# A change to a kernel

A Trainium2 kernel in Tile. Each change is traced through the code before it is run; then its result is given, and at the end why.

## The inputs

From the reference program:

~~~python
D_MODEL = 1024
BATCH = 1
SEQ = 512
DEPTH = 1
HEAD_DIM = 64
RWKV_HEADS = 8
RWKV_WIDTH = RWKV_HEADS * HEAD_DIM
ATT_Q_HEADS = 8
ATT_KV_HEADS = 2
ATT_GROUP = ATT_Q_HEADS // ATT_KV_HEADS
ATT_WIDTH = ATT_Q_HEADS * HEAD_DIM
KV_WIDTH = ATT_KV_HEADS * HEAD_DIM
WINDOW = 128
BLOCK = 128
DECAY_LORA = 32
ICLR_LORA = 32
GATE_LORA = 96
D_FF = 2816
N_BRANCH = 2
RMS_EPS = 1e-6
GN_EPS = 64e-5
RWKV_COLS = 3 * RWKV_WIDTH + DECAY_LORA + ICLR_LORA + GATE_LORA
ATT_COLS = ATT_WIDTH + 2 * KV_WIDTH
GATE_COLS = N_BRANCH * D_MODEL
IN_COLS = RWKV_COLS + ATT_COLS + GATE_COLS
kernel_name = "rwkv7_swa_sink_macaron_hybrid"
_first_inputs = setup_inputs
_narrow_inputs = setup_inputs
~~~

The reference program's inputs, by name, type and shape:

~~~text
x: float32 [1, 512, 1024]
ffn1_norm: float32 [1, 1024]
ffn1_w_gate: float32 [1, 1024, 2816]
ffn1_w_up: float32 [1, 1024, 2816]
ffn1_w_down: float32 [1, 2816, 1024]
mix_norm: float32 [1, 1024]
w_in: float32 [1, 1024, 4512]
rwkv_mu: float32 [1, 1696]
rwkv_w0: float32 [1, 512]
rwkv_w_lora_up: float32 [1, 32, 512]
rwkv_a0: float32 [1, 512]
rwkv_a_lora_up: float32 [1, 32, 512]
rwkv_g_lora_up: float32 [1, 96, 512]
rwkv_k_k: float32 [1, 512]
rwkv_k_a: float32 [1, 512]
rwkv_r_k: float32 [1, 8, 64]
rwkv_ln_w: float32 [1, 512]
rwkv_ln_b: float32 [1, 512]
attn_q_norm: float32 [1, 64]
attn_k_norm: float32 [1, 64]
attn_sinks: float32 [1, 8]
w_branch_rwkv: float32 [1, 512, 1024]
w_branch_attn: float32 [1, 512, 1024]
w_out: float32 [1, 1024, 1024]
ffn2_norm: float32 [1, 1024]
ffn2_w_gate: float32 [1, 1024, 2816]
ffn2_w_up: float32 [1, 1024, 2816]
ffn2_w_down: float32 [1, 2816, 1024]
final_norm: float32 [1, 1024]
~~~

## The kernel

This version passes the check below. Parts that the changes do not touch are left out, as marked.

~~~python
from contextlib import ExitStack, contextmanager
import concourse.bass as bass
import concourse.tile as tile
from concourse import mybir
from concourse._compat import with_exitstack
from concourse.masks import make_identity
F32 = mybir.dt.float32
F32R = mybir.dt.float32r
U8 = mybir.dt.uint8
AF = mybir.ActivationFunctionType
ALU = mybir.AluOpType
AX = mybir.AxisListType
P = 128
T = 512
RW = 512
D = 1024
KT = D // P
DFF = 2816
FT = DFF // P
GROUPS = ((0, 8), (8, 8), (16, 6))
PAIRS = (set(range(4, 22, 2)), set(range(0, 22, 2)))
SUMS = (1, 0, 1, 1)
HT = T // 2
EARLY = 8
SSQ = (0, 0, 1, 0, 1, 0, 1, 0)
FLUSH = {3: 0}
HD = 64
C = 64
NCH = T // C
NB = T // P
DECAY = 0.6065306597126334
RMS_EPS = 1e-6
GN_EPS = 64e-5
NEG = -1.0e30
PITCH = 4 * (16 * C + 16)
TINY = 1.0e-24
COL_R, COL_K, COL_V, COL_L = 0, 512, 1024, 1536
COL_Q, COL_AK, COL_AV, COL_GR, COL_GA = 1696, 2208, 2336, 2464, 3488
WU = 512
WB = {"a": (3, 3, 3), "b": (3, 3, 3)}
JOBS = ("k0 r0 v0 k1 r1 v1 K V q0 k2 r2 v2 q1 k3 r3 v3 q2 q3 "
        + " ".join([f"g{c}" for c in range(16)] + [f"b{c}" for c in range(8)])).split()
RATIO = 0.5
LUMP = 1280.0
XS = (1, 3, 5, 7)
LATE = 6
GEV = 0
AHEAD = 4
LOE = (1,)
WSUM = 1200.0
HOP = 900.0
class InOrder:
    def __init__(self, tc, engine):
        self.tc, self.engine = tc, engine
    def __getattr__(self, name):
        f = getattr(self.engine, name)
        return lambda *a, **k: self.tc.keep_in_program_order(f(*a, **k))
class Counted:
    def __init__(self, pe):
        self.pe, self.clock = pe, 0.0
    def matmul(self, out, lhsT, rhs, **k):
        self.pe.matmul(out, lhsT=lhsT, rhs=rhs, **k)
        self.clock += 4 * max(_free(lhsT) / 2, _free(rhs)) / 2.4
    def transpose(self, out, in_, ident):
        self.pe.transpose(out, in_, ident)
        self.clock += 2 * _free(in_) / 2.4
def interleave(lanes, pe, dense):
    ready = [0.0] * len(lanes)
    live = list(range(len(lanes)))
# ... lines 70 to 76 left out
        before = pe.clock
# ... lines 78 to 86 left out
def _free(a):
    n = 1
    for d in a.shape[1:]:
        n *= d
    return n
# ... lines 92 to 103 left out
):
    nc = tc.nc
    v, s, g, pe, dma = nc.vector, nc.scalar, nc.gpsimd, nc.tensor, nc.sync
    ALLP = slice(0, P)
    const = ctx.enter_context(tc.tile_pool(name="const", bufs=1))
    big = ctx.enter_context(tc.tile_pool(name="big", bufs=1))
    wpool = ctx.enter_context(tc.tile_pool(name="wpool", bufs=4))
    gp = ctx.enter_context(tc.tile_pool(name="gp", bufs=1))
    dram = ctx.enter_context(tc.tile_pool(name="dram", bufs=1, space=bass.MemoryType.DRAM))
    cur = {}
    ps = ctx.enter_context(tc.tile_pool(name="ps", bufs=4, space=bass.MemoryType.PSUM))
    def debug(name, ap):
        if dbg is not None and name in dbg:
            dma.dma_start(out=dbg[name], in_=ap)
    BUFS = {"g": 10, "w": 10, "t": 4, "hl": 4, "sm": 2, "fs": 2, "pt": 2, "AR": 3, "UV": 2, "GT": 2, "X": 2, "Zq": 2, "GI": 2,
            "bv": 2, "qn": 2, "S": 3, "tb": 2, "gt": 1, "xt": 3, "th": 4, "tl": 4, "rq": 2, "rd": 2, "Z": 2, "YT": 2, "W": 2, "h": 16, "wx": 6, "mg": 16, "o": 2}
    def slot(tag="g", shape=(P, T), dtype=F32, name=None):
        pool = gp if tag in ("g", "t", "hl", "sm", "fs", "gt") else cur["x" if tag in ("xt", "th", "tl", "wx") else "p"]
        return pool.tile(list(shape), dtype, tag=tag, name=name or tag, bufs=BUFS.get(tag, 1))
    @contextmanager
    def phase(name, which="p"):
        with tc.tile_pool(name=name, bufs=1) as p_:
            cur[which] = p_
            yield
    def psmm(st="a"):
        return ps.tile([P, T], F32, tag="mm" + st, name="mm", bufs=1)
    def pssm(st="a"):
        return ps.tile([P, T], F32, tag="sm" + st, name="sm", bufs=3)
    def load_raw(src, nk, nc_, st):
        raw = wpool.tile([P, WU], F32, tag="wr" + st, name="wr", bufs=WB[st][0])
        dma.dma_start(out=raw[:, :nk * nc_].rearrange("p (k c) -> p k c", c=nc_), in_=src)
        return raw
    def split_w(raw, nk, nc_, st, e=None):
        n = nk * nc_
        nb = WB[st]
        hi = wpool.tile([P, WU], F32R, tag="wh" + st, name="wh", bufs=nb[1])
        lo = wpool.tile([P, WU], F32R, tag="wl" + st, name="wl", bufs=nb[2])
        s.copy(out=hi[:, :n], in_=raw[:, :n])
        (e or v).tensor_tensor(out=lo[:, :n], in0=raw[:, :n], in1=hi[:, :n].bitcast(F32), op=ALU.subtract)
        return (hi[:, :n].rearrange("p (k c) -> p k c", c=nc_),
                lo[:, :n].rearrange("p (k c) -> p k c", c=nc_))
    def load_cols(w, c0, ncols, k0=0, k1=KT, st="a", raws=None, e=None):
        r = []
        view = None if raws else w.rearrange("(k p) c -> p k c", p=P)
        step = WU // ncols
        for k in range(k0, k1, step):
            n = min(step, k1 - k)
            raw = raws.pop(0) if raws else load_raw(view[:, k:k + n, c0:c0 + ncols], n, ncols, st)
            hi, lo = split_w(raw, n, ncols, st, e)
            r += [(hi[:, i, :], lo[:, i, :]) for i in range(n)]
        return r
    def mm3(acc, lhs, rhs, first=True, last=True):
        n = len(lhs)
        for k in range(n):
            (ah, al), (bh, bl) = lhs[k], rhs[k]
            pe.matmul(acc, lhsT=ah, rhs=bh, start=(first and k == 0), stop=False)
            pe.matmul(acc, lhsT=ah, rhs=bl, start=False, stop=False)
            pe.matmul(acc, lhsT=al, rhs=bh, start=False, stop=(last and k == n - 1))
    def split(src, hi, lo):
        s.copy(out=hi, in_=src)
        v.tensor_tensor(out=lo, in0=src, in1=hi.bitcast(F32), op=ALU.subtract)
    ident = const.tile([P, P], F32, name="ident")
    make_identity(nc, ident)
    ones = const.tile([P, P], F32, name="ones")
# ... lines 168 to 172 left out
    bones = const.tile([P, P], F32R, name="bones")
    g.tensor_copy(out=bones, in_=bones_)
    eps_rms = const.tile([P, 1], F32, name="eps_rms")
    g.memset(eps_rms, RMS_EPS)
    ffn1 = phase("ffn1"), phase("ffn1x", "x")
    for p_ in ffn1:
# ... lines 179 to 181 left out
    dma.dma_start(out=fn1[0:KT, :], in_=ffn1_norm[0].rearrange("(n p) -> n p", p=P))
    xtok = []
    first = {}
    def load_x(j):
        t_ = slot("xt", (P, NB, 2 * P))
        dma.dma_start(out=t_, in_=xv[:, :, j * 2 * P:(j + 1) * 2 * P])
        xtok.append(t_)
    def load_first(which, w, u, st):
        view = w.rearrange("(k p) c -> p k c", p=P)
        first.setdefault(which, []).append(load_raw(view[:, 4 * u:4 * u + 4, 0:P], 4, P, st))
# ... lines 192 to 201 left out
    fn1c = const.tile([P, KT], F32, name="fn1c")
    v.tensor_copy(out=fn1c, in_=vps[:, 0:KT])
    xT = [slot("g", name="xT") for k in range(KT)]
    x1d = dram.tile([D, T], F32, name="x1d")
    xh = [big.tile([P, T], F32R, name=f"xh{k}") for k in range(KT)]
    xl = [big.tile([P, T], F32R, name=f"xl{k}") for k in range(KT)]
    xhl = list(zip(xh, xl))
    rs = big.tile([P, T], F32, name="rs")
    def gain_split(k, src, gcol):
        a = s.activation(xh[k], src, AF.Copy, scale=gcol)
        return a, v.scalar_tensor_tensor(out=xl[k], in0=src, scalar=gcol, in1=xh[k].bitcast(F32),
                                         op0=ALU.mult, op1=ALU.subtract)
    ssq_acc = {}
    def ssq_add(k, src, e=None):
        sq = slot("t")
        s.activation(sq, src, AF.Square)
        if k == 0:
            ssq_acc["t"] = sq
        else:
            o = slot("t")
            e = e or (v if k in (1, 3, 5, 7) else g)
            e.tensor_tensor(out=o, in0=ssq_acc["t"], in1=sq, op=ALU.add)
            ssq_acc["t"] = o
    def newton(var, y0, o, tag="t", add=None):
        t_ = slot(tag)
        s.activation(t_, y0, AF.Square)
        if add is None:
            v.tensor_tensor(out=t_, in0=var, in1=t_, op=ALU.mult)
        else:
            v.scalar_tensor_tensor(out=t_, in0=var, scalar=add, in1=t_, op0=ALU.add, op1=ALU.mult)
        v.scalar_tensor_tensor(out=o, in0=t_, scalar=-3.0, in1=y0, op0=ALU.add, op1=ALU.mult)
    def rs_finish():
        p_ = pssm()
        pe.matmul(p_, lhsT=ones, rhs=ssq_acc["t"], start=True, stop=True)
        var = slot("t")
        s.activation(var, p_, AF.Identity, scale=1.0 / D, bias=eps_rms)
        y0 = slot("t")
        s.activation(y0, var, AF.Abs_reciprocal_sqrt)
        m_ = slot("t")
        newton(var, y0, m_)
        v.tensor_scalar(out=rs, in0=m_, scalar1=-0.5, scalar2=None, op0=ALU.mult)
    pe, v, s = (InOrder(tc, e) for e in (nc.tensor, nc.vector, nc.scalar))
    pgu = [pssm("a"), pssm("b")]
    wgu = [[], []]
    def first_split(j):
        wgu[j] += load_cols(None, 0, P, 0, 4, st="ab"[j], raws=first["gu"[j]])
    def first_mm(k):
        for j in (0, 1):
            mm3(pgu[j], wgu[j][k:k + 1], xhl[k:k + 1], first=(k == 0), last=(k + 1 == KT))
    def keep(k, p_):
        if k in XS:
            s.copy(out=xT[k], in_=p_)
        else:
            v.tensor_copy(out=xT[k], in_=p_)
    kept = []
    for k in range(KT):
        p_ = (psmm if k % 4 < 2 else pssm)("ab"[k % 2])
# ... lines 259 to 272 left out
    for k, p_ in kept:
# ... lines 274 to 282 left out
    rs_finish()
    def block_sums(x0, x1, g0, g1):
        a_ = slot("xt", (P, 4, HT))
        t_ = slot("xt", (P, 4, HT))
        lo_, hi_ = slice(0, HT), slice(HT, T)
        v.tensor_tensor(out=a_[:, 0, :], in0=x0[:, hi_], in1=x0[:, lo_], op=ALU.subtract)
        v.tensor_tensor(out=a_[:, 1, :], in0=x1[:, hi_], in1=x1[:, lo_], op=ALU.subtract)
        s.activation(a_[:, 2, :], x0[:, hi_], AF.Copy, scale=g0)
        s.activation(t_[:, 0, :], a_[:, 0, :], AF.Copy, scale=g0)
        for i, (b0, b1) in enumerate(((x1[:, hi_], t_[:, 0, :]), (x1[:, hi_], a_[:, 2, :]), (a_[:, 1, :], t_[:, 0, :]))):
            v.scalar_tensor_tensor(out=t_[:, 1 + i, :], in0=b0, scalar=g1, in1=b1, op0=ALU.mult, op1=ALU.subtract)
        h_ = slot("th", (P, 4, HT), F32R)
        l_ = slot("tl", (P, 4, HT), F32R)
        split(t_, h_, l_)
        return h_, l_
    tb, late, s1tag = [], [], ["g"]
    def flush(n=0):
        while len(late) > n:
            tb.append(block_sums(*late.pop(0)))
    def ffn_pair(ws, f):
        def b_(c):
            if c < 4:
                flush()
                return [(tb[j][0][:, c, :], tb[j][1][:, c, :]) for j in range(KT // 2)]
            k, t_ = {4: (0, 0), 5: (1, 0), 6: (1, 1)}[c]
            return [tuple(z[2 * j + k][:, t_ * HT:(t_ + 1) * HT] for z in (xh, xl)) for j in range(KT // 2)]
        raw = []
        for st, w in zip("ab", ws):
            w = w.rearrange("(j k p) c -> p j k c", p=P, k=2)
            q = {}
            for m in (0, 1):
                for k in (0, 1):
                    c = slice((f + m) * P, (f + m + 1) * P)
                    if m == 0:
                        q[m, k] = load_raw(w[:, :, k, c], KT // 2, P, st)
                    else:
                        q[m, k] = slot("wx", (P, WU))
                        dma.dma_start(out=q[m, k].rearrange("p (k c) -> p k c", c=P), in_=w[:, :, k, c])
            raw.append(q)
        def tt(e, o, a, b, op=ALU.add):
            e.tensor_tensor(out=o, in0=a, in1=b, op=op)
        def prod(which, c):
            o = pssm("ab"[cnt[0] % 2])
            cnt[0] += 1
            for j in (0, 1):
                mm3(o[:, j * HT:(j + 1) * HT], parts(which(j), j), b_(c))
            return o
        def parts(r, j):
            h_, l_ = split_w(r, KT // 2, P, "ab"[j])
            return [(h_[:, k, :], l_[:, k, :]) for k in range(KT // 2)]
        cnt = [0]
        E = [(v, g)[n] for n in SUMS]
        s1 = slot(s1tag[0], name="s1")
        p_ = prod(lambda j: raw[j][0, 0], 4)
        s.copy(out=s1, in_=p_)
        p_ = prod(lambda j: raw[j][0, 1], 5)
        x0 = slot("xt", (P, 2, T))
        tt(v, x0[:, 0], s1, p_)
        S = [slot("wx", (P, WU)) for _ in (0, 1)]
        for j in (0, 1):
            tt(E[0], S[j], raw[j][1, 0], raw[j][1, 1])
        p5 = prod(lambda j: S[j], 0)
        for j in (0, 1):
            tt(E[1], S[j], S[j], raw[j][0, 0], ALU.subtract)
        p_ = prod(lambda j: S[j], 1)
        tt(v, s1, s1, p_)
        for j in (0, 1):
            tt(E[2], raw[j][1, 0], raw[j][0, 0], raw[j][1, 0], ALU.subtract)
        p_ = prod(lambda j: raw[j][1, 0], 2)
        x1 = slot("xt", (P, 2, T))
        tt(v, x1[:, 0], s1, p_)
        tt(v, s1, s1, p5)
        tt(v, x1[:, 1], x1[:, 0], p5)
        p_ = prod(lambda j: raw[j][1, 1], 3)
        tt(v, x1[:, 0], x1[:, 0], p_, ALU.subtract)
        for j in (0, 1):
            tt(E[3], S[j], raw[j][0, 1], S[j], ALU.subtract)
        p_ = prod(lambda j: S[j], 6)
        tt(v, x0[:, 1], s1, p_)
        return x0, x1
    def ffn_h(wg, wu, f0, nf, pairs, ahead=None):
        hh = []
        def act(gate, up):
            sg = slot("t")
            sv = sg if len(gate.shape) == 2 else sg.rearrange("p (a c) -> p a c", a=2)
            v.tensor_tensor(out=sv, in0=gate, in1=rs if len(gate.shape) == 2 else rs.rearrange("p (a c) -> p a c", a=2),
                            op=ALU.mult)
            s.activation(sg, sg, AF.Silu)
            v.tensor_tensor(out=sv, in0=sv, in1=up, op=ALU.mult)
            h_ = slot("h", dtype=F32R)
            l_ = slot("h", dtype=F32R)
            split(sg, h_, l_)
            hh.append((h_, l_))
        for f in range(f0, f0 + nf):
            if f in FLUSH:
                flush(FLUSH[f])
            if f in pairs:
                for x_ in ffn_pair((wg, wu), f):
                    x_ = x_.rearrange("p t (m c) -> p t m c", m=2)
                    act(x_[:, :, 0, :], x_[:, :, 1, :])
                continue
            if f - 1 in pairs:
                continue
            pw = ahead.pop(0) if ahead else None
            if not pw:
                pw = [load_cols(wg, f * P, P), load_cols(wu, f * P, P, st="b")]
            if isinstance(pw[0], list):
                w, pw = pw, [pssm(), pssm("b")]
                for j in (0, 1):
                    mm3(pw[j], w[j], xhl)
            act(*pw)
        return hh
    rsh = slot("g", name="rsh")
    v.tensor_scalar(out=rsh, in0=rs, scalar1=0.5, scalar2=None, op0=ALU.mult)
    late += [(xT[j], xT[j + 1], fn1c[:, j:j + 1], fn1c[:, j + 1:j + 2]) for j in range(0, KT, 2)]
    for hi_, (f0, nf) in enumerate(GROUPS):
        hh = ffn_h(ffn1_w_gate[0], ffn1_w_up[0], f0, nf, PAIRS[0], [pgu, nextw] if hi_ == 0 else None)
        if hi_ == 0:
            later.close()
            cen = const.tile([P, HD], F32, name="cen")
            for h in (0, 1):
                v.tensor_scalar(out=cen[h * HD:(h + 1) * HD, :], in0=ident[h * HD:(h + 1) * HD, h * HD:(h + 1) * HD],
                                scalar1=-1.0 / HD, scalar2=None, op0=ALU.add)
            gmask = const.tile([P, 6, C], F32, name="gmask")
            g.memset(gmask, 1.0)
            for h in (0, 1):
                sl = gmask[h * HD:(h + 1) * HD]
                for a_, op_ in ((0, ALU.is_gt), (1, ALU.is_gt), (2, ALU.is_ge), (3, ALU.is_ge)):
                    g.affine_select(out=sl[:, a_, :], in_=sl[:, a_, :], compare_op=op_, fill=0.0,
                                    base=0, channel_multiplier=-1, pattern=[[1, C]])
            mcur = const.tile([P, P], F32, name="mcur")
            g.memset(mcur, 1.0)
            g.affine_select(out=mcur, in_=mcur, compare_op=ALU.is_ge, fill=0.0, base=0, channel_multiplier=-1,
                            pattern=[[1, P]])
            pprev = const.tile([P, P], U8, name="pprev")
            pf = slot("t")[:, 0:P]
            g.memset(pf, 1.0)
            g.affine_select(out=pf, in_=pf, compare_op=ALU.is_gt, fill=0.0, base=0, channel_multiplier=-1,
                            pattern=[[1, P]])
            v.tensor_copy(out=pprev, in_=pf)
            negs = const.tile([P, 1], F32, name="negs")
            g.memset(negs, NEG)
            smask = const.tile([P, NCH, C], F32, name="smask")
            g.memset(smask, 1.0)
            g.memset(smask[:, :, 0:1], 0.0)
            ctiny = const.tile([P, 1], F32, name="ctiny")
            g.memset(ctiny, -TINY)
            ctiny2 = const.tile([P, 1], F32, name="ctiny2")
            g.memset(ctiny2, TINY)
            eps_gn = const.tile([P, 1], F32, name="eps_gn")
# ... lines 433 to 437 left out
            def add_rows(name, ap, n):
                nonlocal pos
                g.dma_start(out=vin[pos:pos + n, 0:ap.shape[-1]], in_=ap)
                rows[name] = pos
                pos += n
# ... lines 443 to 458 left out
            NV = pos
            vps = pssm()
            pe.transpose(vps[:, 0:P], vin, ident)
            vec = const.tile([P, NV], F32, name="vec")
            v.tensor_copy(out=vec, in_=vps[:, 0:NV])
            def col(name, i=0):
                return vec[:, rows[name] + i:rows[name] + i + 1]
            mu0 = rows["mu"]
            omu = const.tile([P, 15], F32, name="omu")
            v.tensor_scalar(out=omu, in0=vec[:, mu0:mu0 + 15], scalar1=-1.0, scalar2=1.0, op0=ALU.mult, op1=ALU.add)
            hkk = const.tile([P, 4], F32, name="hkk")
            v.tensor_scalar(out=hkk, in0=vec[:, rows["k_k"]:rows["k_k"] + 4], scalar1=0.5, scalar2=None, op0=ALU.mult)
            omka = const.tile([P, 4], F32, name="omka")
            v.tensor_scalar(out=omka, in0=vec[:, rows["k_a"]:rows["k_a"] + 4], scalar1=-1.0, scalar2=1.0,
                            op0=ALU.mult, op1=ALU.add)
            hlnw = const.tile([P, 4], F32, name="hlnw")
            v.tensor_scalar(out=hlnw, in0=vec[:, rows["ln_w"]:rows["ln_w"] + 4], scalar1=-0.5, scalar2=None, op0=ALU.mult)
            qkg = const.tile([P, 2], F32, name="qkg")
            v.tensor_tensor(out=qkg[:, 0:1], in0=col("qn"), in1=col("kn"), op=ALU.mult)
            v.tensor_scalar(out=qkg[:, 1:2], in0=qkg[:, 0:1], scalar1=-0.5 * HD ** -0.5, scalar2=None, op0=ALU.mult)
            sink = const.tile([P, 8], F32, name="sink")
            g.dma_start(out=sink, in_=attn_sinks.partition_broadcast(P) if len(attn_sinks.shape) == 1
                        else attn_sinks[0].partition_broadcast(P))
        for k in range(KT):
            pd = psmm("ab"[k % 2])
            mm3(pd, load_cols(ffn1_w_down[0], k * P, P, f0, f0 + nf, st="ab"[k % 2]), hh)
            t_ = slot("t")
            v.tensor_tensor(out=t_, in0=pd, in1=rsh, op=ALU.mult)
            v.tensor_tensor(out=xT[k], in0=xT[k], in1=t_, op=ALU.add)
            if hi_ == len(GROUPS) - 1:
                gain_split(k, xT[k], col("mix_norm", k))
                ssq_add(k, xT[k])
                dma.dma_start(out=x1d[k * P:(k + 1) * P, :], in_=xT[k])
                debug(f"x1_{k}", xT[k])
    for p_ in ffn1[::-1]:
        p_.__exit__(None, None, None)
    rs_finish()
    win = w_in[0]
    def evac_shift(p_, mi, o, n=P):
        pt = slot("pt", (P, T + 4))
        g.memset(pt[:, 0:1], 0.0)
        v.tensor_tensor(out=pt[:n, 1:T + 1], in0=p_[:n], in1=rs[:n], op=ALU.mult)
        s.activation(o[:n], pt[:n, 1:T + 1], AF.Copy, scale=omu[:n, mi:mi + 1])
        v.scalar_tensor_tensor(out=o[:n], in0=pt[:n, 0:T], scalar=vec[:n, mu0 + mi:mu0 + mi + 1],
                               in1=o[:n], op0=ALU.mult, op1=ALU.add)
        return o
    mix1 = phase("mix1")
    mix1.__enter__()
    rsc = slot("rsc", (P, 2, NB))
    prs = pssm("b")
    for b in range(NB):
        pe.transpose(prs[:, b * P:(b + 1) * P], rs[:, b * P:(b + 1) * P], ident)
    prv = prs.rearrange("p (b c) -> p b c", c=P)[:, :, 0]
    v.tensor_copy(out=rsc[:, 0, :], in_=prv)
    s.activation(rsc[:, 1, :], prv, AF.Square, scale=HD ** -0.5)
    lor = [slot("GT", (P, 5, T), name="lor") for _ in (0, 1)]
    wlo, glo, l0, l1 = (lor[0][:, a, :] for a in range(4))
# ... lines 516 to 521 left out
    lod = dram.tile([3, RW, T], F32, name="lod")
    raw = load_raw(win.rearrange("(k p) c -> p k c", p=P)[:, :, COL_L:COL_L + HD], KT, HD, "a")
    lw = []
    for u in (0, 1):
        hi, lo = (wpool.tile([P, WU], F32R, tag=t_, name=t_, bufs=WB["a"][1]) for t_ in ("wha", "wla"))
# ... lines 527 to 547 left out
    gd = dram.tile([2 * D, T], F32, name="gd")
    COLS = {"k": COL_K, "r": COL_R, "v": COL_V, "q": COL_Q, "K": COL_AK, "V": COL_AV, "g": COL_GR, "b": 0}
    SHIFT = {"k": 4, "r": 0, "v": 8}
# ... lines 551 to 581 left out
    def next_job():
        for n, what in enumerate(jobs):
            c, i = what[0], int(what[1:] or 0)
            if c == "b" and not yas or c in SHIFT and i > begun["p"] + 1 or c == "q" and i > begun["a"] + 1:
                continue
            return jobs.pop(n)
        return None
    def dense_stream():
        ahead = []
        count = 0
# ... lines 592 to 620 left out
    def load_yas():
        for i in range(4):
            o = slot("t")
            dma.dma_start(out=o, in_=yd_[(4 + i) * P:(5 + i) * P, :])
            h_, l_ = (slot("w", dtype=F32R, name="yas") for _ in (0, 1))
            split(o, h_, l_)
            yas.append((h_, l_))
# ... lines 628 to 630 left out
    def need(*whats):
        while not all(w_ in done for w_ in whats):
            yield 300.0
# ... lines 634 to 653 left out
    gis = [dram.tile([2 * NCH * PITCH], F32, name="gi", bufs=2) for _ in (0, 1)]
    for a in gis:
        a = a[:].rearrange("(p c) -> p c", p=P)
        dma.dma_start(out=a[:, 0:T], in_=zero)
        dma.dma_start(out=a[:, T:], in_=zero[:, 0:a.shape[1] - T])
    def head_sums(x_, sx="a"):
        hi = slot("t", dtype=F32R, name="hi")
        s.copy(out=hi, in_=x_)
        lo = slot("t", dtype=F32R, name="lo")
        v.tensor_tensor(out=lo, in0=x_, in1=hi.bitcast(F32), op=ALU.subtract)
        yield WSUM
        o = pssm(sx)
        pe.matmul(o, lhsT=bones, rhs=hi, start=True, stop=False)
        pe.matmul(o, lhsT=bones, rhs=lo, start=False, stop=True)
        sp.clock += 430.0
        return o
    def lod_load(kind, i):
        o = slot("g")
        dma.dma_start(out=o, in_=lod[kind, i * P:(i + 1) * P, :])
        return o
    yd_ = dram.tile([D, T], F32, name="yd_")
    def prep(i):
# ... lines 676 to 678 left out
        sg = lod_load(0, i)
        av = lod_load(1, i)
        AR = slot("AR", (P, NCH, 2, C))
# ... lines 682 to 693 left out
        s.activation(E1, sg, AF.Exp, scale=-DECAY)
        s.activation(E2, dc, AF.Exp, scale=-DECAY)
        s.activation(E3, dc, AF.Exp, scale=DECAY)
# ... lines 697 to 700 left out
        s.activation(sq, km, AF.Square, scale=col("k_k", i))
# ... lines 702 to 708 left out
        newton(var, y0, m_, add=TINY)
# ... lines 710 to 714 left out
        BK = slot("BK", (P, NCH, 2, C))
        HS = (slice(0, HD), slice(HD, P))
# ... lines 717 to 720 left out
        s.activation(av, av, AF.Identity, scale=col("k_a", i), bias=omka[:, i:i + 1])
# ... lines 722 to 729 left out
        GT = slot("GT", (P, NCH // 2, 2, 6, C))
# ... lines 731 to 744 left out
        UV = slot("UV", (P, NCH, 2, C))
        s.copy(out=UV[HD:P, :, 0, :], in_=c3(pvv)[HD:P])
        v.tensor_copy(out=UV[0:HD, :, 1, :], in_=c3(pvv)[0:HD])
        st[i] = dict(AR=AR, GT=GT, UV=UV, q=q)
# ... lines 749 to 751 left out
        bv = slot("bv")
# ... lines 753 to 755 left out
    def blocks(t, b, i, j):
        base = t[:, i * b:(i + 1) * b, j * b:(j + 1) * b]
        ap = [list(q_) for q_ in base.ap]
        return bass.AP(tensor=base.tensor, offset=base.offset, ap=[ap[0], [2 * b * 17, 8 // b], ap[1], ap[2]])
    def bmm(o, a_, b_, pr, n, b, r=None):
        r = r or b
        np_ = o.shape[0]
        pv_ = pr[0:np_, 0:n * r * b * b].rearrange("p (m s c u) -> p m s c u", m=n, s=r, c=b)
        sh = [np_, r, b, b]
        for m in range(n):
            v.tensor_tensor(out=pv_[:, m], in0=a_[:, m].unsqueeze(2).broadcast_to(sh),
                            in1=b_[:, m].rearrange("p u c -> p c u").unsqueeze(1).broadcast_to(sh), op=ALU.mult)
        v.tensor_reduce(out=o, in_=pv_, axis=AX.X, op=ALU.add)
    def solve(i, st):
        GT = st["GT"]
        GI = slot("GI", (P, NCH, C))
        U = slot("U", (HD, 16, 16))
        Y = slot("Y", (HD, 16, 16))
# ... lines 774 to 777 left out
        tm = dram.tile([2 * NCH * PITCH], F32, name="tm", bufs=2)
        yd = dram.tile([HD, 256], F32, name="yd", bufs=2)
        gi = gis[i % 2]
        def mats(a, h):
            return a[h * NCH * PITCH:(h + 1) * NCH * PITCH].rearrange("(n z) -> n z", z=PITCH)[:, 0:C * C].rearrange(
                "n (s c) -> s n c", c=C)
        def diag(a, b, n, off):
            a = a[:].rearrange("(m z) -> m z", z=PITCH * b // C)[0:n]
            ap = [list(q_) for q_ in a.ap]
            return bass.AP(tensor=a.tensor, offset=a.offset + off, ap=[ap[0], [C, 16], [1, 16]])
# ... lines 788 to 790 left out
        dma.dma_start(out=U, in_=diag(tm, 16, HD, 0))
# ... lines 792 to 796 left out
        for b in (2, 4, 8):
            pr = slot("pr", (P, 512))
            V = slot("V", (HD, 64))[:, 0:8 * b].rearrange("p (m s c) -> p m s c", s=b, c=b)
# ... lines 800 to 802 left out
        dma.dma_start(out=yd, in_=Yf)
# ... lines 804 to 808 left out
        dma.dma_start(out=diag(gi, 16, HD, 0), in_=Y)
        yield 4500.0
        pr = slot("pr", (P, 512))
        W, X = slot("W", (P, 1, 4, 16)), slot("W", (P, 1, 4, 16))
        for o, a_, b_ in ((W, Y0, U1), (X, W, Y1)):
# ... lines 814 to 823 left out
    def wkv(i, sx):
# ... lines 825 to 827 left out
        HS = (slice(0, HD), slice(HD, P))
        OS = (slice(HD, P), slice(0, HD))
# ... lines 830 to 857 left out
        for n in range(NCH):
# ... lines 859 to 865 left out
            X = slot("X", (P, C))
# ... lines 867 to 902 left out
        dma.dma_start(out=gl, in_=lod[2, i * P:(i + 1) * P, :])
# ... lines 904 to 908 left out
        s.activation(var, pv_, AF.Identity, scale=1.0 / HD, bias=eps_gn)
# ... lines 910 to 917 left out
        v.tensor_tensor(out=ysb, in0=ysb, in1=st[i]["bv"], op=ALU.add)
# ... lines 919 to 924 left out
    def qk_norm(x_, gcol, o):
        sq = slot("w", name="tb")
        s.activation(sq, x_, AF.Square)
        yield 1000.0
        pss = yield from head_sums(sq, "b")
        yield 500.0
        var = slot("w", name="tb")
        s.activation(var, pss, AF.Identity, scale=1.0 / HD, bias=eps_rms)
        y0 = slot("w", name="tb")
        s.activation(y0, var, AF.Abs_reciprocal_sqrt)
        newton(var, y0, y0, "w")
        v.scalar_tensor_tensor(out=o, in0=x_, scalar=gcol, in1=y0, op0=ALU.mult, op1=ALU.mult)
# ... lines 937 to 960 left out
        rq = slot("rq", (P, 4, NB, 2))
# ... lines 962 to 972 left out
    def att(i):
        yield from att_q(i)
        (qn, rq), (kd, vtv) = qs_[i], kvs[0]
        kv = i // 2
        po = pssm("b")
        for h in (0, 1):
            hq = 2 * i + h
            hs = slice(h * HD, (h + 1) * HD)
            S = slot("w", name="S")
# ... lines 982 to 1031 left out
        dma.dma_start(out=yd_[(4 + i) * P:(5 + i) * P, :], in_=o)
        debug(f"ya{i}", o)
        yield 0.0
    st = [None] * 4
    kvs, qs_ = [], []
    def lane_p(j):
        for i in (j, j + 2):
            while i > 1 and st[i - 1] is None:
                yield 300.0
            yield from prep(i)
            yield from solve(i, st[i])
    def lane_w(j):
        for i in (j, j + 2):
            yield from wkv(i, "ab"[j])
    def lane_a():
        yield from att_kv()
        for i in range(4):
            yield from att(i)
        yield 3000.0
        load_yas()
        yield 3000.0
    interleave([lane_w(0), lane_w(1), lane_p(0), lane_p(1), lane_a()], sp, dense)
    for _ in dense:
# ... lines 1055 to 1062 left out
    ffn2x = phase("ffn2x", "x")
# ... lines 1064 to 1067 left out
        mg = []
# ... lines 1069 to 1081 left out
        acc = [[slot("g", name="acc") for _ in (0, 1)] for b in range(NB)]
# ... lines 1083 to 1104 left out
    prc = pssm()
    for b in range(NB):
        pe.transpose(prc[:, b * P:(b + 1) * P], rs[:, b * P:(b + 1) * P], ident)
    rcol = const.tile([P, NB], F32, name="rcol")
    v.tensor_scalar(out=rcol, in0=prc.rearrange("p (b c) -> p b c", c=P)[:, :, 0], scalar1=0.5, scalar2=None,
                    op0=ALU.mult)
    ffn2 = phase("ffn2")
    ffn2.__enter__()
    fs = const.tile([P, NB, 8], F32, name="fs")
    ov = out[0].rearrange("(b p) d -> p b d", p=P)
    for hi_, (f0, nf) in enumerate(GROUPS):
        hh = ffn_h(ffn2_w_gate[0], ffn2_w_up[0], f0, nf, PAIRS[1])
        if hi_ == len(GROUPS) - 1:
            fnb = [slot("wx", name="fnb") for _ in (0, 1)]
            for j in (0, 1):
                s.dma_start(out=fnb[j], in_=final_norm[0, j * 512:(j + 1) * 512].partition_broadcast(P))
        for dh in (0, 1):
            wd = []
            for f in range(nf):
                wd += load_cols(ffn2_w_down[0], dh * 512, 512, f0 + f, f0 + f + 1, st="ab"[f % 2])
            pds = ([psmm(), psmm("b"), pssm(), pssm("b")] if dh == 0
                   else [pssm(), pssm("b"), pssm(), pssm("b")])
            end = hi_ == len(GROUPS) - 1 and dh == 1
            nt = 6 if end else 0
            def down(f, b):
                bs = slice(b * P, (b + 1) * P)
                mm3(pds[b], [(a[:, bs], c[:, bs]) for a, c in hh[f:f + 1]], wd[f:f + 1],
                    first=(f == 0), last=(f + 1 == nf))
            for f in range(nf - nt):
                for b in range(NB):
                    down(f, b)
            for b in range(NB):
                for f in range(nf - nt, nf):
                    down(f, b)
                a_ = acc[b][dh]
                v.scalar_tensor_tensor(out=a_, in0=pds[b], scalar=rcol[:, b:b + 1], in1=a_, op0=ALU.mult, op1=ALU.add)
                if hi_ == len(GROUPS) - 1 and dh == 0:
                    j_ = slot("t")
                    s.activation(j_, a_, AF.Square, scale=1.0 / 32, accum_out=fs[:, b, 0:1])
                    v.tensor_scalar(out=fs[:, b, 1:2], in0=fs[:, b, 0:1], scalar1=RMS_EPS, scalar2=None, op0=ALU.add)
                    v.tensor_tensor(out=a_, in0=a_, in1=fnb[0], op=ALU.mult)
                if end:
                    m0, m1, y0, va, t0, t1, r_ = (fs[:, b, j:j + 1] for j in range(1, 8))
                    j_ = slot("t")
                    s.activation(j_, a_, AF.Square, scale=1.0 / 32, accum_out=m1)
                    s.activation(y0, m1, AF.Abs_reciprocal_sqrt, bias=m0)
                    v.tensor_tensor(out=va, in0=m1, in1=m0, op=ALU.add)
                    v.tensor_scalar(out=t0, in0=y0, scalar1=y0, scalar2=va, op0=ALU.mult, op1=ALU.mult)
                    v.tensor_scalar(out=t1, in0=t0, scalar1=-0.5, scalar2=1.5, op0=ALU.mult, op1=ALU.add)
                    v.tensor_tensor(out=r_, in0=t1, in1=y0, op=ALU.mult)
                    s.activation(acc[b][0], acc[b][0], AF.Copy, scale=r_)
# ... lines 1156 to 1160 left out
_INS = ["x", "ffn1_norm", "ffn1_w_gate", "ffn1_w_up", "ffn1_w_down", "mix_norm", "w_in", "rwkv_mu", "rwkv_w0",
# ... lines 1162 to 1164 left out
_OUTS = [((1, 512, 1024), "float32")]
def kernel(**inputs):
# ... lines 1167 to 1173 left out
    for name in _INS:
        a = _np.ascontiguousarray(inputs[name])
        arrays[f"in_{name}_dram"] = a
        args.append(nc.dram_tensor(f"in_{name}_dram", a.shape, _mybir.dt.from_np(a.dtype), kind="ExternalInput").ap())
    for i, (shape, dtype) in enumerate(_OUTS):
        dt = _mybir.dt.from_np(_np.dtype(dtype))
        args.append(nc.dram_tensor(f"out_{i}_dram", shape, dt, kind="ExternalOutput").ap())
# ... lines 1181 to 1186 left out
~~~

## The check

Each version is built for the chip and then run in the instruction-level simulator with its race detector on. The run must end, and the outputs must be finite and agree with the reference within bounds. A version can fail by a data race, a semaphore race, a deadlock, NaN or inf, wrong values, a read of memory that it has not written, or a refusal by the build. The simulator fills memory that was never written with NaN and refuses most reads of bytes that still belong to an earlier tile. Tile gives a tile its slot at its first write; tiles of one tag take their slots in the order in which the code first writes them, while other ready work may be reordered; a deadlock over slots is found when the kernel is built.

## Change 1, to the kernel above

~~~diff
--- before.py
+++ after.py
@@ -17,7 +17,10 @@
 KT = D // P
 DFF = 2816
 FT = DFF // P
-GROUPS = ((0, 8), (8, 8), (16, 6))
+GROUPS = ((0, 6), (6, 6), (12, 6), (18, 4))
+DOWN = (((0,), (0,), (0,), (0,)), ((0,), (0,), (0,), (0,)))
+HSUMS = (1, 1, 1, 1)
+DMUL = 1
 PAIRS = (set(range(4, 22, 2)), set(range(0, 22, 2)))
 SUMS = (1, 0, 1, 1)
 HT = T // 2
@@ -116,9 +119,9 @@
         if dbg is not None and name in dbg:
             dma.dma_start(out=dbg[name], in_=ap)
     BUFS = {"g": 10, "w": 10, "t": 4, "hl": 4, "sm": 2, "fs": 2, "pt": 2, "AR": 3, "UV": 2, "GT": 2, "X": 2, "Zq": 2, "GI": 2,
-            "bv": 2, "qn": 2, "S": 3, "tb": 2, "gt": 1, "xt": 3, "th": 4, "tl": 4, "rq": 2, "rd": 2, "Z": 2, "YT": 2, "W": 2, "h": 16, "wx": 6, "mg": 16, "o": 2}
+            "bv": 2, "qn": 2, "S": 3, "tb": 2, "gt": 1, "xt": 3, "th": 4, "tl": 4, "rq": 2, "rd": 2, "Z": 2, "YT": 2, "W": 2, "h": 12, "hh": 3, "hm": 3, "wx": 6, "mg": 16, "o": 2}
     def slot(tag="g", shape=(P, T), dtype=F32, name=None):
-        pool = gp if tag in ("g", "t", "hl", "sm", "fs", "gt") else cur["x" if tag in ("xt", "th", "tl", "wx") else "p"]
+        pool = gp if tag in ("g", "t", "hl", "sm", "fs") else cur["x" if tag in ("xt", "th", "tl", "wx") else "p"]
         return pool.tile(list(shape), dtype, tag=tag, name=name or tag, bufs=BUFS.get(tag, 1))
     @contextmanager
     def phase(name, which="p"):
@@ -299,69 +302,81 @@
     def flush(n=0):
         while len(late) > n:
             tb.append(block_sums(*late.pop(0)))
-    def ffn_pair(ws, f):
-        def b_(c):
-            if c < 4:
-                flush()
-                return [(tb[j][0][:, c, :], tb[j][1][:, c, :]) for j in range(KT // 2)]
-            k, t_ = {4: (0, 0), 5: (1, 0), 6: (1, 1)}[c]
-            return [tuple(z[2 * j + k][:, t_ * HT:(t_ + 1) * HT] for z in (xh, xl)) for j in range(KT // 2)]
-        raw = []
-        for st, w in zip("ab", ws):
-            w = w.rearrange("(j k p) c -> p j k c", p=P, k=2)
-            q = {}
-            for m in (0, 1):
-                for k in (0, 1):
-                    c = slice((f + m) * P, (f + m + 1) * P)
-                    if m == 0:
-                        q[m, k] = load_raw(w[:, :, k, c], KT // 2, P, st)
-                    else:
-                        q[m, k] = slot("wx", (P, WU))
-                        dma.dma_start(out=q[m, k].rearrange("p (k c) -> p k c", c=P), in_=w[:, :, k, c])
-            raw.append(q)
+    def wx_load(src, st, m):
+        if m == 0:
+            return load_raw(src, src.shape[1], src.shape[2], st)
+        o = slot("wx", (P, WU))
+        dma.dma_start(out=o[:, :src.shape[1] * src.shape[2]].rearrange("p (k c) -> p k c", c=src.shape[2]), in_=src)
+        return o
+    def winograd(load, shapes, prod):
+        J = (0, 1)
+        n = [a * b for a, b in shapes]
+        raw = [{(m, k): load(j, m, k) for m in J for k in J} for j in J]
+        count = [0]
         def tt(e, o, a, b, op=ALU.add):
             e.tensor_tensor(out=o, in0=a, in1=b, op=op)
-        def prod(which, c):
-            o = pssm("ab"[cnt[0] % 2])
-            cnt[0] += 1
-            for j in (0, 1):
-                mm3(o[:, j * HT:(j + 1) * HT], parts(which(j), j), b_(c))
+        def sums(e, outs, a, b, op=ALU.add):
+            for j in J:
+                tt((v, g)[e], outs[j][:, :n[j]], a(j)[:, :n[j]], b(j)[:, :n[j]], op)
+        def pr(which, c):
+            o = pssm("ab"[count[0] % 2])
+            count[0] += 1
+            prod(o, [split_w(which(j), *shapes[j], "ab"[j]) for j in J], c)
             return o
-        def parts(r, j):
-            h_, l_ = split_w(r, KT // 2, P, "ab"[j])
-            return [(h_[:, k, :], l_[:, k, :]) for k in range(KT // 2)]
-        cnt = [0]
-        E = [(v, g)[n] for n in SUMS]
         s1 = slot(s1tag[0], name="s1")
-        p_ = prod(lambda j: raw[j][0, 0], 4)
+        p_ = pr(lambda j: raw[j][0, 0], 4)
         s.copy(out=s1, in_=p_)
-        p_ = prod(lambda j: raw[j][0, 1], 5)
+        p_ = pr(lambda j: raw[j][0, 1], 5)
         x0 = slot("xt", (P, 2, T))
         tt(v, x0[:, 0], s1, p_)
-        S = [slot("wx", (P, WU)) for _ in (0, 1)]
-        for j in (0, 1):
-            tt(E[0], S[j], raw[j][1, 0], raw[j][1, 1])
-        p5 = prod(lambda j: S[j], 0)
-        for j in (0, 1):
-            tt(E[1], S[j], S[j], raw[j][0, 0], ALU.subtract)
-        p_ = prod(lambda j: S[j], 1)
+        S = [slot("wx", (P, WU)) for _ in J]
+        sums(SUMS[0], S, lambda j: raw[j][1, 0], lambda j: raw[j][1, 1])
+        p5 = pr(lambda j: S[j], 0)
+        sums(SUMS[1], S, lambda j: S[j], lambda j: raw[j][0, 0], ALU.subtract)
+        p_ = pr(lambda j: S[j], 1)
         tt(v, s1, s1, p_)
-        for j in (0, 1):
-            tt(E[2], raw[j][1, 0], raw[j][0, 0], raw[j][1, 0], ALU.subtract)
-        p_ = prod(lambda j: raw[j][1, 0], 2)
+        S3 = [raw[j][1, 0] for j in J]
+        sums(SUMS[2], S3, lambda j: raw[j][0, 0], lambda j: S3[j], ALU.subtract)
+        p_ = pr(lambda j: S3[j], 2)
         x1 = slot("xt", (P, 2, T))
         tt(v, x1[:, 0], s1, p_)
         tt(v, s1, s1, p5)
         tt(v, x1[:, 1], x1[:, 0], p5)
-        p_ = prod(lambda j: raw[j][1, 1], 3)
+        p_ = pr(lambda j: raw[j][1, 1], 3)
         tt(v, x1[:, 0], x1[:, 0], p_, ALU.subtract)
-        for j in (0, 1):
-            tt(E[3], S[j], raw[j][0, 1], S[j], ALU.subtract)
-        p_ = prod(lambda j: S[j], 6)
+        sums(SUMS[3], S, lambda j: raw[j][0, 1], lambda j: S[j], ALU.subtract)
+        p_ = pr(lambda j: S[j], 6)
         tt(v, x0[:, 1], s1, p_)
         return x0, x1
-    def ffn_h(wg, wu, f0, nf, pairs, ahead=None):
-        hh = []
+    def block(z, sums_, c):
+        if c < 4:
+            return [tuple(t_[:, c, :] for t_ in a) for a in sums_]
+        k, t_ = {4: (0, 0), 5: (1, 0), 6: (1, 1)}[c]
+        return [tuple(a[:, t_ * HT:(t_ + 1) * HT] for a in z[j + k]) for j in range(0, len(z), 2)]
+    def tiles(w):
+        return [[a[:, k, :] for a in w] for k in range(w[0].shape[1])]
+    def ffn_pair(ws, f):
+        def load(j, m, k):
+            c = slice((f + m) * P, (f + m + 1) * P)
+            return wx_load(ws[j].rearrange("(j k p) c -> p j k c", p=P, k=2)[:, :, k, c], "ab"[j], m)
+        def prod(o, w, c):
+            if c < 4:
+                flush()
+            for j in (0, 1):
+                mm3(o[:, j * HT:(j + 1) * HT], tiles(w[j]), block(xhl, tb, c))
+        return winograd(load, [(KT // 2, P)] * 2, prod)
+    def hidden_sums(x0, x1):
+        t_ = slot("xt", (P, 4, HT))
+        lo_, hi_ = slice(0, HT), slice(HT, T)
+        for i, (a, b) in enumerate(((x0[:, hi_], x0[:, lo_]), (x1[:, hi_], t_[:, 0, :]), (x1[:, hi_], x0[:, hi_]),
+                                    (t_[:, 1, :], x1[:, lo_]))):
+            (v, g)[HSUMS[i]].tensor_tensor(out=t_[:, i, :], in0=a, in1=b, op=ALU.subtract)
+        h_ = slot("hh", (P, 4, HT), F32R)
+        l_ = slot("hm", (P, 4, HT), F32R)
+        split(t_, h_, l_)
+        return h_, l_
+    def ffn_h(wg, wu, f0, nf, pairs, ahead=None, sums_=False):
+        hh, hs, raw_ = [], [], []
         def act(gate, up):
             sg = slot("t")
             sv = sg if len(gate.shape) == 2 else sg.rearrange("p (a c) -> p a c", a=2)
@@ -373,6 +388,10 @@
             l_ = slot("h", dtype=F32R)
             split(sg, h_, l_)
             hh.append((h_, l_))
+            raw_.append(sg)
+            if sums_ and len(raw_) == 2:
+                hs.append(hidden_sums(*raw_))
+                raw_.clear()
         for f in range(f0, f0 + nf):
             if f in FLUSH:
                 flush(FLUSH[f])
@@ -391,29 +410,18 @@
                 for j in (0, 1):
                     mm3(pw[j], w[j], xhl)
             act(*pw)
-        return hh
+        return hh, hs
     rsh = slot("g", name="rsh")
     v.tensor_scalar(out=rsh, in0=rs, scalar1=0.5, scalar2=None, op0=ALU.mult)
     late += [(xT[j], xT[j + 1], fn1c[:, j:j + 1], fn1c[:, j + 1:j + 2]) for j in range(0, KT, 2)]
     for hi_, (f0, nf) in enumerate(GROUPS):
-        hh = ffn_h(ffn1_w_gate[0], ffn1_w_up[0], f0, nf, PAIRS[0], [pgu, nextw] if hi_ == 0 else None)
+        hh, hs = ffn_h(ffn1_w_gate[0], ffn1_w_up[0], f0, nf, PAIRS[0], [pgu, nextw] if hi_ == 0 else None, DOWN[0][hi_])
         if hi_ == 0:
             later.close()
             cen = const.tile([P, HD], F32, name="cen")
             for h in (0, 1):
                 v.tensor_scalar(out=cen[h * HD:(h + 1) * HD, :], in0=ident[h * HD:(h + 1) * HD, h * HD:(h + 1) * HD],
                                 scalar1=-1.0 / HD, scalar2=None, op0=ALU.add)
-            gmask = const.tile([P, 6, C], F32, name="gmask")
-            g.memset(gmask, 1.0)
-            for h in (0, 1):
-                sl = gmask[h * HD:(h + 1) * HD]
-                for a_, op_ in ((0, ALU.is_gt), (1, ALU.is_gt), (2, ALU.is_ge), (3, ALU.is_ge)):
-                    g.affine_select(out=sl[:, a_, :], in_=sl[:, a_, :], compare_op=op_, fill=0.0,
-                                    base=0, channel_multiplier=-1, pattern=[[1, C]])
-            mcur = const.tile([P, P], F32, name="mcur")
-            g.memset(mcur, 1.0)
-            g.affine_select(out=mcur, in_=mcur, compare_op=ALU.is_ge, fill=0.0, base=0, channel_multiplier=-1,
-                            pattern=[[1, P]])
             pprev = const.tile([P, P], U8, name="pprev")
             pf = slot("t")[:, 0:P]
             g.memset(pf, 1.0)
@@ -422,9 +430,6 @@
             v.tensor_copy(out=pprev, in_=pf)
             negs = const.tile([P, 1], F32, name="negs")
             g.memset(negs, NEG)
-            smask = const.tile([P, NCH, C], F32, name="smask")
-            g.memset(smask, 1.0)
-            g.memset(smask[:, :, 0:1], 0.0)
             ctiny = const.tile([P, 1], F32, name="ctiny")
             g.memset(ctiny, -TINY)
             ctiny2 = const.tile([P, 1], F32, name="ctiny2")
@@ -479,17 +484,34 @@
             sink = const.tile([P, 8], F32, name="sink")
             g.dma_start(out=sink, in_=attn_sinks.partition_broadcast(P) if len(attn_sinks.shape) == 1
                         else attn_sinks[0].partition_broadcast(P))
-        for k in range(KT):
-            pd = psmm("ab"[k % 2])
-            mm3(pd, load_cols(ffn1_w_down[0], k * P, P, f0, f0 + nf, st="ab"[k % 2]), hh)
+        def down_done(k, y):
             t_ = slot("t")
-            v.tensor_tensor(out=t_, in0=pd, in1=rsh, op=ALU.mult)
+            tv, xv_, rv = (a.rearrange("p (t c) -> p t c", t=2) if len(y.shape) == 3 else a for a in (t_, xT[k], rsh))
+            (v if len(y.shape) == 2 else (v, g)[DMUL]).tensor_tensor(out=tv, in0=y, in1=rv, op=ALU.mult)
             v.tensor_tensor(out=xT[k], in0=xT[k], in1=t_, op=ALU.add)
             if hi_ == len(GROUPS) - 1:
                 gain_split(k, xT[k], col("mix_norm", k))
                 ssq_add(k, xT[k])
                 dma.dma_start(out=x1d[k * P:(k + 1) * P, :], in_=xT[k])
                 debug(f"x1_{k}", xT[k])
+        for d in (0, 1):
+            if d in DOWN[0][hi_]:
+                def load(j, m, k):
+                    c = slice((4 * d + 2 * j + m) * P, (4 * d + 2 * j + m + 1) * P)
+                    w = ffn1_w_down[0][f0 * P:(f0 + nf) * P].rearrange("(j k p) c -> p j k c", p=P, k=2)
+                    return wx_load(w[:, :, k, c], "ab"[j], m)
+                def prod(o, w, c):
+                    for j in (0, 1):
+                        mm3(o[:, j * HT:(j + 1) * HT], tiles(w[j]), block(hh, hs, c))
+                ys_ = winograd(load, [(nf // 2, P)] * 2, prod)
+                for j in (0, 1):
+                    for m in (0, 1):
+                        down_done(4 * d + 2 * j + m, ys_[m][:, :, j * HT:(j + 1) * HT])
+                continue
+            for k in range(4 * d, 4 * d + 4):
+                pd = psmm("ab"[k % 2])
+                mm3(pd, load_cols(ffn1_w_down[0], k * P, P, f0, f0 + nf, st="ab"[k % 2]), hh)
+                down_done(k, pd)
     for p_ in ffn1[::-1]:
         p_.__exit__(None, None, None)
     rs_finish()
@@ -504,6 +526,20 @@
         return o
     mix1 = phase("mix1")
     mix1.__enter__()
+    gmask = cur["p"].tile([P, 6, C], F32, name="gmask")
+    g.memset(gmask, 1.0)
+    for h in (0, 1):
+        sl = gmask[h * HD:(h + 1) * HD]
+        for a_, op_ in ((0, ALU.is_gt), (1, ALU.is_gt), (2, ALU.is_ge), (3, ALU.is_ge)):
+            g.affine_select(out=sl[:, a_, :], in_=sl[:, a_, :], compare_op=op_, fill=0.0,
+                            base=0, channel_multiplier=-1, pattern=[[1, C]])
+    mcur = cur["p"].tile([P, P], F32, name="mcur")
+    g.memset(mcur, 1.0)
+    g.affine_select(out=mcur, in_=mcur, compare_op=ALU.is_ge, fill=0.0, base=0, channel_multiplier=-1,
+                    pattern=[[1, P]])
+    smask = cur["p"].tile([P, NCH, C], F32, name="smask")
+    g.memset(smask, 1.0)
+    g.memset(smask[:, :, 0:1], 0.0)
     rsc = slot("rsc", (P, 2, NB))
     prs = pssm("b")
     for b in range(NB):
@@ -1112,20 +1148,46 @@
     ffn2.__enter__()
     fs = const.tile([P, NB, 8], F32, name="fs")
     ov = out[0].rearrange("(b p) d -> p b d", p=P)
+    def half_norm(b):
+        a_ = acc[b][0]
+        j_ = slot("t")
+        s.activation(j_, a_, AF.Square, scale=1.0 / 32, accum_out=fs[:, b, 0:1])
+        v.tensor_scalar(out=fs[:, b, 1:2], in0=fs[:, b, 0:1], scalar1=RMS_EPS, scalar2=None, op0=ALU.add)
+        v.tensor_tensor(out=a_, in0=a_, in1=fnb[0], op=ALU.mult)
     for hi_, (f0, nf) in enumerate(GROUPS):
-        hh = ffn_h(ffn2_w_gate[0], ffn2_w_up[0], f0, nf, PAIRS[1])
+        hh, hs = ffn_h(ffn2_w_gate[0], ffn2_w_up[0], f0, nf, PAIRS[1], sums_=DOWN[1][hi_])
         if hi_ == len(GROUPS) - 1:
-            fnb = [slot("wx", name="fnb") for _ in (0, 1)]
+            fnb = [slot("h", name="fnb") for _ in (0, 1)]
             for j in (0, 1):
                 s.dma_start(out=fnb[j], in_=final_norm[0, j * 512:(j + 1) * 512].partition_broadcast(P))
         for dh in (0, 1):
+            if dh in DOWN[1][hi_]:
+                cuts = (0, (nf // 2 + 1) // 2, nf // 2)
+                def load(q, m, k):
+                    c = slice(dh * 512 + m * 256, dh * 512 + (m + 1) * 256)
+                    w = ffn2_w_down[0][f0 * P:(f0 + nf) * P].rearrange("(j k p) c -> p j k c", p=P, k=2)
+                    return wx_load(w[:, cuts[q]:cuts[q + 1], k, c], "ab"[q], m)
+                def prod(o, w, c):
+                    h_ = block(hh, hs, c)
+                    for b in (0, 1):
+                        mm3(o[:, b * 256:(b + 1) * 256], [[a[:, b * P:(b + 1) * P] for a in z] for z in h_],
+                            tiles(w[0]) + tiles(w[1]))
+                ys_ = winograd(load, [(cuts[q + 1] - cuts[q], 256) for q in (0, 1)], prod)
+                for b in range(NB):
+                    for m in (0, 1):
+                        a_ = acc[b][dh][:, m * 256:(m + 1) * 256]
+                        v.scalar_tensor_tensor(out=a_, in0=ys_[m][:, b // 2, (b % 2) * 256:(b % 2 + 1) * 256],
+                                               scalar=rcol[:, b:b + 1], in1=a_, op0=ALU.mult, op1=ALU.add)
+                    if hi_ == len(GROUPS) - 1 and dh == 0:
+                        half_norm(b)
+                continue
             wd = []
             for f in range(nf):
                 wd += load_cols(ffn2_w_down[0], dh * 512, 512, f0 + f, f0 + f + 1, st="ab"[f % 2])
             pds = ([psmm(), psmm("b"), pssm(), pssm("b")] if dh == 0
                    else [pssm(), pssm("b"), pssm(), pssm("b")])
             end = hi_ == len(GROUPS) - 1 and dh == 1
-            nt = 6 if end else 0
+            nt = min(6, nf) if end else 0
             def down(f, b):
                 bs = slice(b * P, (b + 1) * P)
                 mm3(pds[b], [(a[:, bs], c[:, bs]) for a, c in hh[f:f + 1]], wd[f:f + 1],
@@ -1139,10 +1201,7 @@
                 a_ = acc[b][dh]
                 v.scalar_tensor_tensor(out=a_, in0=pds[b], scalar=rcol[:, b:b + 1], in1=a_, op0=ALU.mult, op1=ALU.add)
                 if hi_ == len(GROUPS) - 1 and dh == 0:
-                    j_ = slot("t")
-                    s.activation(j_, a_, AF.Square, scale=1.0 / 32, accum_out=fs[:, b, 0:1])
-                    v.tensor_scalar(out=fs[:, b, 1:2], in0=fs[:, b, 0:1], scalar1=RMS_EPS, scalar2=None, op0=ALU.add)
-                    v.tensor_tensor(out=a_, in0=a_, in1=fnb[0], op=ALU.mult)
+                    half_norm(b)
                 if end:
                     m0, m1, y0, va, t0, t1, r_ = (fs[:, b, j:j + 1] for j in range(1, 8))
                     j_ = slot("t")
~~~

### Trace

1. Hunks in order.
- `GROUPS` becomes 6, 6, 6, 4; `DOWN` selects half 0 in every group; `HSUMS` and `DMUL` select GpSimd.
- `BUFS`: `h` 16→12, new `hh` 3 and `hm` 3; `gt` moves from `gp` to `cur["p"]`.
- `ffn_pair` is split into `wx_load`, `winograd`, `block`, `tiles`; new `hidden_sums` (tags `xt`, `hh`, `hm`).
- `act` keeps `sg` (tag `t`) until its partner exists.
- `gmask`, `mcur`, `smask` leave `const`.
- The ffn1 down projection, rows 0..3, goes through `winograd`; new `down_done`.
- The three masks are rebuilt in `mix1`.
- ffn2: `half_norm`, `fnb` in tag `h`, `dh == 0` through `winograd`, `nt = min(6, nf)`.

2. Groups against pairs. `PAIRS[0]` is 4, 6, …, 20. Group 0 runs f = 0..3 singly and then pair 4; the others run pairs 6, 8, 10 / 12, 14, 16 / 18, 20. No pair crosses a group edge. `hh` has 6, 6, 6, 4 entries and `hs` 3, 3, 3, 2. `DOWN[0][hi_]` is `(0,)`, a non-empty tuple, so `sums_` is true.

3. Do the hidden sums match what `winograd` expects? With B00, B01 the halves of `x0` and B10, B11 those of `x1`, `block_sums` gives t0 = B01−B00, t1 = B11−t0, t2 = B11−B01, t3 = (B11−B10)−t0. `hidden_sums` gives the same t0, t1, t2, and t3 = `t_[:, 1, :]` − `x1[:, lo_]` = B11−t0−B10. The two agree. `block` with c = 4, 5, 6 takes `z[j + k]` for j = 0, 2, 4, which matches `"(j k p) c"` with k = 2.

4. Is `x1[:, 0]` right? With S1 = A10+A11, S2 = S1−A00, S3 = A00−A10, it is P1 + S2·t1 + S3·t2 − A11·t3. The B00 terms are A00 + S2 − A11 = A10. The B10 term is +A11. The B01 terms are −S2 − S3 + A11 = 0. The B11 terms are S2 + S3 − A11 = 0. The result is A10·B00 + A11·B10, as required.

5. Partial tiles. ffn1 down has shapes (3,128), n = 384, and (2,128), n = 256, in the last group. ffn2 with nf = 6 has `cuts` (0,2,3), shapes (2,256) and (1,256), n = 512 and 256; nf = 4 has (0,1,2), n = 256 twice. Is the unwritten tail read? The DMA writes `[:, :nk * nc_]`, `sums` slices all three operands by `[:, :n[j]]`, and `split_w` reads `raw[:, :n]`. The tail is never touched. `tiles(w[0]) + tiles(w[1])` has 3 (or 2) entries, as has `h_`.

6. Output indices. ffn1: weight columns `4*d + 2*j + m` land in `o[:, j*HT:(j+1)*HT]` of `ys_[m]`, and `down_done(4*d + 2*j + m, ys_[m][:, :, j*HT:…])` reads that slice as [128, 2, 256], token half first, as `rsh` is rearranged. ffn2: `o[:, b*256:…]` holds tokens t·256 + b·128. Block 3 reads `ys_[m][:, 1, 256:512]` and block 0 reads `[:, 0, 0:256]`; columns `m*256` match `load`. `half_norm(b)` follows both m.

7. Operands and engines. `hidden_sums` on GpSimd reads `sg` and `t_`, both SBUF. In `down_done` a 3-D `y` is an `xt` tile and goes to GpSimd; the 2-D PSUM `pd` stays on `v` through `len(y.shape) == 2`. The Trainium skill ("GPSIMD Engine Reference") warns that consecutive Pool instructions are no barrier across cores. Here t1 reads t0 on the same partitions, hence the same core, and Tile adds the wait on the tile as well.

8. PSUM. The products take a, b, a (`p5`), b, a, b, a. `p5` is live with product 4 only, so tag `sma` holds 2 of 3. Each bank gets two groups, columns 0:256 and 256:512. The Trainium skill ("PSUM — Partial Sum Buffer") states that matmuls complete in program order and that a start clears bits, not data. The first `mm3` has ended before the second starts, so its sums survive.

9. Live tiles in program order.
- `h`: 6×2 = 12 of 12; last group 8 + 2 `fnb` = 10.
- `hh`, `hm`: 3 of 3.
- `wx`: four m = 1 loads + two `S` = 6 of 6. `fnb` no longer sits there.
- `wr`: 2 of 3 per stream.
- `xt`: `x1` (plus `x0` at most) and `t_` give 3; a `flush` at c = 0 has `x0` + 2 = 3.
- `t`: two `sg`; in the last group the running sum, `t_`, `sq`, `o` give at most 4.
- `g`: 8 `xT` + `rsh` + `s1` = 10 of 10; the earlier `s1` ends with `tt(v, x0[:, 1], s1, p_)`.
- End pass: nt = 4, `wd` holds 2 per stream of 3.
No first write waits on a reader that comes later in the code. `flush` at f = 3 reads `xT` before the first `down_done` overwrites it.

10. Moved masks. They are written directly after `mix1.__enter__()`, ahead of `interleave`, which runs `prep`, `wkv` and `att`. The removed block carried only GpSimd writes to these tiles. The readers of the masks and the user of `gt` are in lines left out.

11. SBUF per partition during an FFN phase, in bytes.
- `big` 17×2048 = 34816
- `wpool` 18×2048 = 36864
- `gp` (10+4)×2048 = 28672
- x pool: `xt` 12288 + `th` 16384 + `tl` 16384 + `wx` 12288 = 57344
- p pool, `h`, `hh` and `hm` alone: 24576 + 12288 + 12288 = 49152
These sum to 206848. `const`, padded to 32: at most four [128,128] tiles 2048, `cen` 256, `pprev` 128, `vec` at most 512, `omu` 64, `fs` 128, twelve small tiles 384, together at most 3520. The total of these is at most 210368. The Trainium skill ("SBUF — State Buffer") gives about 208 KiB. The margin over these is about 2,500, or about 1,400 if `fn1` and `vin` take 512 each. With the 4096 of masks still in `const` the sum would exceed the limit; their move brings it under. In `mix1` the masks and `gt` only change pool, so that total is unchanged. Any use of tags `o`, `hl`, `sm`, `fs`, and what `later` holds, is left out.

12. Weighing. No printed line gives a wrong value, an unwritten read or a slot cycle. The only open item is space: the printed allocations fit with about 2 KiB to spare, and an unseen tile in an FFN phase could bring a refusal by the build. The riskiest new access is the in-place `sums` on partly loaded `wx` and `wr` tiles, closed by `outs[j][:, :n[j]], a(j)[:, :n[j]], b(j)[:, :n[j]]`. The forecast is a pass, with a space refusal as the next most likely outcome.

Verdict before the run: it passes the check (chance of passing: 70 in 100).

### Result

The version passed the check.

## Why change 1 passed

A near version deadlocked:

~~~text
DeadlockException: Deadlock detected!
Tile wr_14014 (needed by I-14015, InstDMACopy from kernel.py::137) is waiting for a slot of tag 'wra' of pool 'wpool' (bufs=3); all of that tag's slots are held by wr_13794, wr_13796, wr_14002.
Tile wr_14020 (needed by I-14021, InstDMACopy from kernel.py::137) is waiting for a slot of tag 'wrb' of pool 'wpool' (bufs=3); all of that tag's slots are held by wr_13802, wr_13804, wr_14008.
[cut]
~~~

From that version to this one:

~~~diff
--- before.py
+++ after.py
@@ -1158,5 +1158,5 @@
         hh, hs = ffn_h(ffn2_w_gate[0], ffn2_w_up[0], f0, nf, PAIRS[1], sums_=DOWN[1][hi_])
         if hi_ == len(GROUPS) - 1:
-            fnb = [slot("wx", name="fnb") for _ in (0, 1)]
+            fnb = [slot("h", name="fnb") for _ in (0, 1)]
             for j in (0, 1):
                 s.dma_start(out=fnb[j], in_=final_norm[0, j * 512:(j + 1) * 512].partition_broadcast(P))
~~~

The tightest place is tag `wx` in the last ffn2 group. `BUFS` gives `"wx": 6`. One `winograd` call keeps four `m == 1` loads and two `S` tiles live together, since `raw[j][1, 1]` is read for product 3 and `S[j]` for product 6.

In the near version `fnb` took two `wx` slots before that call. `fnb[0]` is read by `half_norm(b)` after `ys_`, and `fnb[1]` likely in lines left out, so 8 tiles met 6 slots. The four loads filled the tag. `S` could then never be written, so `raw[j][0, 0]` and `raw[j][0, 1]`, read again by later `sums`, stayed live. The message shows loads in `load_raw` that wait on `wra` and `wrb`. Two early holders per tag are likely those tiles; the third is likely a `dh == 1` load. A `wx` line is not in the printed part, which is cut.

`slot("h", name="fnb")` closes it: nf = 4 gives 8 `h` tiles plus 2, 10 of 12. The earlier kernel had `fnb` in `wx` too, but its last `ffn_pair` ended before them.

The check states that a slot is taken at first write; Tile then holds it until the tile's last access. The near version never built, so nothing reached a chip.

The trace in hindsight. The forecast was right. Step 9 decided it: `wx` at 6 of 6 with `fnb` gone, `h` at 8 + 2 = 10 of 12. Step 8 slipped in one clause: `p5` is live across two later products, the `c = 1` one in `smb` and the `c = 2` one in `sma`, not one; its count of 2 of 3 for `sma` holds. The sums 206848 and 210368 recompute.

Step 11 rested on left-out lines: the sizes of `bones_`, `vec`, `fn1`, `vin` and the count of small `const` tiles were estimates. Step 10 rested on unseen readers of the masks. Step 9's "at most 4" for `t` was not walked instruction by instruction. The pass settles space and slots for the build. Step 12 ranked space and partial tiles as the main risks, while the near version broke at the full `wx` tag.

To carry over. When a change moves a routine that fills every slot of a tag to a new point in the kernel, list each long-lived tile of that tag written before the call and read after it, and add it to the routine's peak against `bufs`.
